# A change to a kernel

A Trainium2 kernel in raw Bass. Each change is traced through the code before it is run; then its result is given, and at the end why.

## The inputs

From the reference program:

~~~python
D_MODEL = 1024
BATCH = 1
SEQ = 256
DEPTH = 2
F32 = jnp.float32
RMS_EPS = 1e-6
NEG = -1e30
N_ATTN_HEADS = 8
ATTN_HEAD_DIM = 64
ATTN_WIDTH = N_ATTN_HEADS * ATTN_HEAD_DIM
REL_BUCKETS = 32
REL_MAX_DIST = 1024
SSD_HEADS = 24
SSD_HEAD_DIM = 64
SSD_INNER = SSD_HEADS * SSD_HEAD_DIM
SSD_GROUPS = 4
SSD_STATE = 128
SSD_CONV = 4
SSD_CHUNK = 128
SSD_XBC = SSD_INNER + 2 * SSD_GROUPS * SSD_STATE
SWA_KV_HEADS = 2
SWA_WINDOW = 128
SWA_BLOCK = 128
GDN_HEADS = 12
GDN_HEAD_DIM = 128
GDN_INNER = GDN_HEADS * GDN_HEAD_DIM
GDN_CONV = 4
GDN_CHUNK = 64
MOBA_BLOCK = 256
MOBA_TOPK = 3
MOBA_QBLOCK = 128
FFN_DIM = 2816
FFN_CONV = 3
MIX_WIDTH = SSD_INNER + ATTN_WIDTH
AB_SIZES = (SSD_INNER, SSD_XBC, SSD_HEADS, ATTN_WIDTH, SWA_KV_HEADS * ATTN_HEAD_DIM, SWA_KV_HEADS * ATTN_HEAD_DIM)
AB_COLS = sum(AB_SIZES)
AB_SPLITS = tuple(int(v) for v in np.cumsum(AB_SIZES)[:-1])
CD_COLS = sum(CD_SIZES)
CD_SPLITS = tuple(int(v) for v in np.cumsum(CD_SIZES)[:-1])
~~~

The reference program's inputs, by name, type and shape:

~~~text
x: float32 [1, 256, 1024]
c: float32 [1, 1024]
rel_bias: float32 [32, 8]
norm_w: float32 [2, 4, 1024]
ada_w: float32 [2, 1024, 6144]
ada_b: float32 [2, 6144]
ab_w_in: float32 [1, 1024, 4888]
ab_w_out: float32 [1, 2048, 1024]
ssd_conv_w: float32 [1, 4, 2560]
ssd_conv_b: float32 [1, 2560]
ssd_dt_bias: float32 [1, 24]
ssd_a_log: float32 [1, 24]
ssd_d: float32 [1, 24]
ssd_norm_w: float32 [1, 1536]
swa_sinks: float32 [1, 8]
cd_w_in: float32 [1, 1024, 7704]
cd_w_out: float32 [1, 2048, 1024]
gdn_conv_w: float32 [1, 4, 4608]
gdn_dt_bias: float32 [1, 12]
gdn_a_log: float32 [1, 12]
gdn_norm_w: float32 [1, 128]
ffn_w_up: float32 [2, 1024, 5632]
ffn_conv_w: float32 [2, 3, 5632]
ffn_conv_b: float32 [2, 5632]
ffn_w_down: float32 [2, 2816, 1024]
~~~

## The kernel

This version passes the check below. Parts that the changes do not touch are left out, as marked.

~~~python
from contextlib import ExitStack
import numpy as np
import concourse.bass as bass
from concourse import mybir
F32 = mybir.dt.float32
F32R = mybir.dt.float32r
ACT = mybir.ActivationFunctionType
ALU = mybir.AluOpType
AX = mybir.AxisListType
ds = bass.ds
P = 128
D_MODEL, SEQ = 1024, 256
DT = D_MODEL // P
NB = SEQ // P
AH, AD = 8, 64
SSD_H, SSD_P, SSD_G = 24, 64, 4
HPG = SSD_H // SSD_G
GH, GD, GC = 12, 128, 64
# ... lines 19 to 21 left out
XBC_T, ZT, GQ_T, MIX_T = 20, 12, 36, 16
# ... lines 23 to 30 left out
PARTS, UNITS = layout()
# ... lines 32 to 47 left out
BASE = 16
# ... lines 49 to 69 left out
    for lv in range(LEVELS):
# ... lines 71 to 90 left out
def build(nc, w_dram, ada_dram, x_dram, prm_dram, row_dram, cst_dram, bucket_dram, rel_dram, scratch, out_dram):
    with ExitStack() as ctx:
        sem = lambda name: ctx.enter_context(nc.semaphore(name))
        cursor = [-(-nc.sbuf_base // 32) * 32]
        def sb(name, shape, dt=F32, at=None):
            size = int(np.prod(shape[1:])) * 4
            off = cursor[0] if at is None else at
            t = nc.alloc_sbuf_tensor_at(name, [P] + list(shape[1:]), dt, offset=off)
            if at is None:
                cursor[0] += -(-size // 32) * 32
            return t
# ... lines 102 to 105 left out
        KB = 1024
# ... lines 107 to 119 left out
        at_hi, at_lo = region(22 * KB), region(22 * KB)
# ... lines 121 to 134 left out
        conv1 = sb("conv1", [P, GQ_T, SEQ], at=arena)
# ... lines 136 to 167 left out
        mmat = sb("mmat", [P, 2, 4, P], at=arena + 68 * KB)
        cexp = sb("cexp", [P, 2, 4, P], at=arena + 72 * KB)
# ... lines 170 to 178 stand in the diff
        group_inv = sb("group_inv", [P, 256], at=arena + 77 * KB)
        y_mix = sb("y_mix", [P, ZT, SEQ], at=arena)
        NS = NB * GH
        v_tok = sb("v_tok", [P, NB, GH, GD], at=arena + 48 * KB)
        k_tok = sb("k_tok", [P, NB, GH, GD], at=arena + 36 * KB)
        attn_t = sb("attn_t", [P, NS, GC], at=arena + 60 * KB)
        state = sb("state", [P, GH, GD], at=arena + 72 * KB)
        dec = sb("dec", [P, NS, GC], at=at_lo + 12 * KB)
        sys_t = sb("sys_t", [P, NS, GC], at=arena + 72 * KB)
# ... lines 188 to 196 stand in the diff
        q_sq = sb("q_sq", [P, 3, 2, SEQ], at=at_hi + 8 * KB)
        k_junk = sb("k_junk", [P, 4, GD], at=at_hi)
        resid = sb("resid", [P, 2, 2, 4, GD], at=at_hi)
        v_new = sb("v_new", [P, 2, 3, 4, GD], at=at_lo)
# ... lines 201 to 203 left out
        PB = [ctx.enter_context(nc.psum_tensor(f"proj{i}", [P, 512], F32)) for i in range(4)]
        AB = [ctx.enter_context(nc.psum_tensor(f"acc{i}", [P, 512], F32)) for i in range(4)]
        BANKS = PB + AB
        ada_ps = AB[3]
        def C(name, a=0, n=None, p0=0, p1=P):
            n = n or 128
            return cst[p0:p1, CST[name] + a:CST[name] + a + n]
# ... lines 211 to 231 left out
        d_high, d_rows = sem("ssd_high"), sem("ssd_rows")
        z_silu = sem("z_silu")
        dt_read, conv_first, conv_taps, conv_done = (sem(n) for n in ("dt_read", "conv_first", "conv_taps", "conv_done"))
        copied = sem("copied")
# ... lines 236 to 239 left out
        s_turned, s_copied, s_out, s_rounded, s_ready = (
            sem(n) for n in ("s_turned", "s_copied", "s_out", "s_rounded", "s_ready"))
# ... lines 242 to 249 left out
        b_mm, b_solved, b_moved = sem("block_mm"), sem("block_solved"), sem("block_moved")
        v_turned, v_copied, k_turned, k_copied = (sem(n) for n in ("v_turned", "v_copied", "k_turned", "k_copied"))
        g_cum_mm, g_cum, g_tail, g_tot = (sem(n) for n in ("gdn_cum_mm", "gdn_cum", "gdn_tail", "gdn_total"))
        g_decay_mm, g_diff, g_decay, g_gram_mm, g_gram = (
# ... lines 254 to 256 left out
        g_scaled = sem("gdn_scaled")
# ... lines 258 to 260 left out
        zeroed = sem("zeroed")
# ... lines 262 to 280 left out
        before = {n: max((m for m in freed if m < n and bank_id(m) == bank_id(n)), default=None) for n in freed}
# ... lines 282 to 311 left out
        def S(name, a=0, n=48, p0=0, p1=P):
            names.setdefault(name, len(names))
            assert len(names) <= 34
            return small[p0:p1, names[name], a:a + n]
        NORM_AT = {"y_ms": 0, "y_part": 4, "y_rms": 6, "y_inv": 8, "x_ms": 10, "x_rms": 12, "x_inv": 14, "root_table": 16, "x_part": 17}
        M = lambda name, a, n: S("norm", NORM_AT[name] + a, n)
        def bc(ap, *shape):
            return ap.broadcast_to(list(shape))
# ... lines 320 to 323 left out
        last_copy = {q: freed[PARTS[q][0] + PARTS[q][1] - 1][1] for q in ("k0", "v0", "z0", "k1", "v1", "z1")}
        O_BANK = (AB[3], PB[2])
        Y_BANK = (AB[2], AB[3], PB[2])
        POSTS = ("out0", "down0", "out1", "down1")
# ... lines 328 to 343 left out
        V_BANK = (PB[0], PB[1])
        OUT_STEPS = [(g, b) for g in range(GH // 4) for b in range(NB)]
# ... lines 346 to 352 stand in the diff
        block = ctx.enter_context(nc.Block())
        @block.sync
        def _(sp):
# ... lines 356 to 372 left out
            def stream(n0, end):
                if end - n0 >= 4:
                    with sp.Fori(0, (end - n0) // 4) as i:
                        for j in range(4):
                            load_w(n0 + j, i)
                for n in range(n0 + (end - n0) // 4 * 4, end):
                    load_w(n)
            def hankel_load(v):
                src = bass.AP(tensor=scratch.tensor, offset=v * 384, ap=[[1, P], [768, AH], [1, SEQ]])
                sp.dma_start(biases[v][:, :, :], src).then_inc(hankel_landed, 16)
# ... lines 383 to 417 left out
            sp.wait_ge(s_ready, 4)
# ... lines 419 to 471 left out
        def _(pe):
            def mm(out, a, b, start=True, stop=True):
                return pe.matmul(out, a, b, start=start, stop=stop, skip_group_check=True)
# ... lines 475 to 531 left out
            def turn_dt(layer):
                bank = banks[PARTS[f"dt{layer}"][0]]
# ... lines 534 to 537 left out
            def project(name, some=None, done=0):
                n0 = PARTS[name][0]
                def step(k, i, j):
                    if isinstance(k, int) and k < done:
                        return
                    n = n0 + j
                    if name == "up0" and isinstance(k, int) and k == 3:
                        pe.wait_ge(mods_read, 4)
                    if before[n] is not None:
                        s, at, per = freed[before[n]]
                        pe.wait_ge(s, 4 * per * i + at)
                    for a in range(2):
                        pe.wait_ge(w_split, 8 * i + 2 * n + a + 1)
                        hi, lo, _ = w_half(n, a)
                        for q in range(4):
                            t = 4 * a + q
                            for p_, (u, v) in enumerate(((hi, h_hi), (hi, h_lo), (lo, h_hi))):
                                last = mm(banks[n][:, 0:SEQ], u[:, q], v[:, t], t == 0 and p_ == 0, t == 7 and p_ == 2)
                        last.then_inc(w_used, 1)
                    if name[:-1] == "conv" and isinstance(k, int) and k == 1:
                        turn_dt(int(name[-1]))
                    ada_with(name, k)
                if some is None:
                    units(pe, name, step)
                else:
                    for k in some:
                        step(k, 0, k)
# ... lines 565 to 649 left out
            def attention(layer):
                n8 = AH * layer
                pe.wait_ge(conv_taps, 3 * (XBC_T + layer * GQ_T))
                pe.wait_ge(copied, last_copy[f"k{layer}"])
                if layer:
                    pe.wait_ge(g_decay, 6)
                for h in range(AH):
# ... lines 657 to 661 left out
                    mm(AB[h % 3][:, SEQ:SEQ + P], q_[:, P:2 * P], k_[:, 0:P]).then_inc(s_scored, 1)
# ... lines 663 to 674 left out
                else:
# ... lines 676 to 680 left out
                    pe.wait_ge(g_gram, 2)
                pe.wait_ge(copied, last_copy[f"v{layer}"])
                def values(t):
                    pe.wait_ge(s_copied, n8 + 2 * t + 2)
                    if t >= 2:
                        pe.wait_ge(s_ready, 4 * layer + t - 1)
                    for b, at, probs, first, end in ((0, 0, 2, True, True), (0, P, 0, True, False), (1, P, 1, False, True)):
                        for e in range(2):
                            h = 2 * t + e
                            c0 = AD * (h if layer else h // 4)
                            last = mm(O_BANK[t % 2][AD * e:AD * e + AD, at:at + P], att_v[:, b, c0:c0 + AD],
                                      backwards(probs_t[:, h % 4, probs * P:probs * P + P]), first, end)
                            if b:
                                last.then_inc(s_out, 1)
                for h in range(AH):
# ... lines 696 to 701 left out
                    if layer and h == 1:
                        pe.wait_ge(g_gram, 3)
                    if h in (2, 4, 6):
                        values(h // 2 - 1)
                    if layer and h == 1:
                        pe.wait_ge(g_gram, 4)
                        gram(2)
                    if layer == 0 and h == 3:
                        ada_quad(7)
# ... lines 711 to 720 stand in the diff
                if n >= 3:
                    pe.wait_ge(d_y, n - 2)
# ... lines 723 to 730 left out
            def ssd():
# ... lines 732 to 736 left out
                for m in range(7):
                    bank = item(m)
                    for q in range(4):
                        t, b = 4 * (m % 3) + q, m // 3
                        src = conv0[:, t, b * P:b * P + P] if m < 6 else conv0[:, 12 + q, 0:P]
# ... lines 742 to 744 left out
                for b in range(NB):
                    bank = item(7 + b)
# ... lines 747 to 765 left out
                def decay_rows(n):
# ... lines 767 to 769 left out
                    if n in (0, 6):
                        pe.wait_ge(d_rows, b + 1)
                    pick = bc(four[0:64, h0 // 4 + 2 * b:h0 // 4 + 2 * b + 1], 64, P)
                    mm(AB[n % 2][:, :], pick, cum_rows[0:64, b].rearrange("p a b -> p (a b)")).then_inc(d_decay_mm, 1)
# ... lines 774 to 831 left out
            def turn_values(n):
# ... lines 833 to 837 left out
                for q in range(4):
                    b, h = (4 * n + q) // GH, (4 * n + q) % GH
                    last = pe.transpose(AB[(n + 2) % 4][:, q * P:q * P + P], conv1[:, 24 + h, b * P:b * P + P], C("ident"))
                last.then_inc(v_turned, 1)
            def decay_sums():
# ... lines 843 to 860 stand in the diff
                        b, h = (8 * m + q) // GH, (8 * m + q) % GH
                        for j in range(2):
                            t = slice(b * P + j * GC, b * P + j * GC + GC)
                            last = mm(GRAM_BANK[2 * m + w][j * GC:j * GC + GC, q * GC:q * GC + GC], conv1[:, 12 + h, t],
                                      conv1[:, rhs + h, t])
                    last.then_inc(g_gram_mm, 1)
            def take_blocks():
                for q in range(4):
                    mm(BANKS[0][32 * q:32 * q + 32, :], C("pick", 0, 32), cst[:, 0:512])
                for c in range(BASE):
                    for q in range(4):
                        eye = C("ident").rearrange("p (j r) -> p j r", j=2)[:, :, BASE * q:BASE * q + BASE]
                        last = mm(BANKS[0][32 * q:32 * q + NS, 32 * c:32 * c + 32], sys_t[:, :, BASE * q + c], eye)
                last.then_inc(b_mm, 1)
            def return_blocks():
                pe.wait_ge(b_moved, 4)
                rows_ = block_rows.rearrange("p j q r c -> p (j q r) c")
                cols_ = block_cols.rearrange("p j q c r -> p (j q c) r")
                for u, bank in enumerate(BLOCK_BANKS):
                    if u == 4:
                        pe.wait_ge(b_solved, 5)
                    if u >= 6:
                        pe.wait_ge(b_moved, u - 1)
                    for i in range(4):
                        k = 4 * (u % 4) + i
                        src = (rows_ if u < 4 else cols_)[:, :, k]
# ... lines 887 to 907 stand in the diff
                            project("z1", some=(Z_WITH[lv, m],))
                        pe.wait_ge(i_y, 3 * lv + m + 1)
# ... lines 910 to 915 stand in the diff
                    c, g = SCAN[n]
                    if not c:
                        return
                    pe.wait_ge(c_state, 3 * (c - 1) + g + 1)
                    if n >= 4:
                        pe.wait_ge(c_resid, n)
                    if n >= 6:
                        pe.wait_ge(c_o, n - 5)
                    for q in range(4):
                        h = 4 * g + q
                        last = mm(BANKS[0][row_half(c), q * GD:q * GD + GD], conv1[:, 12 + h, c * GC:c * GC + GC], state[:, h])
                        mm(SCAN_O[n % 3][row_half(c + 1), q * GD:q * GD + GD], conv1[:, h, c * GC:c * GC + GC], state[:, h], q == 0, False)
                    last.then_inc(c_ks_mm, 1)
# ... lines 929 to 939 left out
                def solve_and_read(n, m):
                    if n < len(SCAN):
                        c, g = SCAN[n]
                        pe.wait_ge(c_resid, n + 1)
                        if n == 1:
                            pe.wait_ge(zeroed, 8)
                        if n >= 2:
                            pe.wait_ge(c_vnew, n - 1)
                    for q in range(4):
# ... lines 949 to 954 left out
                        if m >= 0:
                            c_, g_ = SCAN[m]
                            h = 4 * g_ + q
                            last = mm(SCAN_O[m % 3][row_half(c_ + 1), q * GD:q * GD + GD], attn_t[:, c_ // 2 * GH + h],
# ... lines 959 to 968 stand in the diff
                        solve_and_read(n - 1, n - 2)
                pe.wait_ge(c_o, 12)
                for n, (g, b) in enumerate(OUT_STEPS):
# ... lines 972 to 1067 left out
        def _(act):
            chain = [0]
            def link(ins):
                chain[0] += 1
                ins.then_inc(act_step, 1)
                act.wait_ge(act_step, chain[0])
# ... lines 1074 to 1078 left out
            def round_half(n, a, i=0):
# ... lines 1080 to 1087 left out
                hi, _, src = w_half(n, a)
                act.activation(hi, src, ACT.Copy).then_inc(w_rounded, 1)
            def stream(name, before=None, after=None, some=None):
                n0, cnt = PARTS[name]
                def step(k, i, j):
                    n = n0 + j
                    if name in POSTS:
                        if isinstance(k, int) and k >= cnt - 2:
                            return
                        round_half(n + 2, 0, i)
                        round_half(n + 2, 1, i)
                        if isinstance(k, int) and k == cnt - 3:
                            round_half(n + 3, 0)
                            round_half(n + 3, 1)
                        if isinstance(k, int) and k == (11 if cnt == MIX_T else 17):
                            gain_rows(POSTS.index(name))
                        return
                    round_half(n + 2, 0, i)
                    if n in FIRST:
                        round_half(n + 2, 1)
                    if before is not None:
                        act.wait_ge(w_used, 8 * i + 2 * n + 2)
                        act.nop(nofuse=True)
                        before(k, i, j, banks[n][:, 0:SEQ])
                    if n not in FIRST:
                        round_half(n + 2, 1, i)
                    if after is not None and j:
                        after(k - 1, i, j - 1)
                if some is None:
                    units(act, name, step)
                else:
                    for k in some:
                        step(k, 0, k)
                if after is not None:
                    after(cnt - 1, 0, cnt - 1)
            def conv(layer):
                dst, base = convs[layer], layer * XBC_T
                cnt = (XBC_T, GQ_T)[layer]
                def first(k, i, j, ps):
# ... lines 1127 to 1134 left out
            def up(layer):
                base = 2 * FT * layer
                def first(k, i, j, ps):
# ... lines 1138 to 1160 left out
            def post_norm(post):
                end = 2 * sum(PARTS[POSTS[post]])
# ... lines 1163 to 1219 left out
            def attention(layer):
# ... lines 1221 to 1245 left out
                for h in range(AH):
# ... lines 1247 to 1249 left out
                    act.activation(probs_t[:, h % 4], AB[h % 3][:, 0:384], ACT.Copy).then_inc(s_copied, 1)
# ... lines 1251 to 1261 left out
            def attention_out(layer, t):
                act.wait_ge(s_out, AH * layer + 2 * t + 2)
                act.activation(a_hi[:, 18 + t], O_BANK[t % 2][:, 0:SEQ], ACT.Copy).then_inc(s_rounded, 1)
# ... lines 1265 to 1273 left out
            def copy_z(k, i, j, ps):
                act.activation(zs[:, k], ps, ACT.Copy).then_inc(copied, 1)
            def z_to_silu(k, i, j, ps):
                act.activation(zs1[:, k], ps, ACT.Silu).then_inc(copied, 1)
            def silu_z():
                act.wait_ge(copied, last_copy["z0"])
                for g in range(4):
                    act.activation(zs[:, 3 * g:3 * g + 3], zs[:, 3 * g:3 * g + 3], ACT.Silu).then_inc(z_silu, 1)
            def ssd():
                flat = lambda ap: ap.rearrange("p a b -> p (a b)")
                def item(m, dst, width=512):
                    act.wait_ge(d_item_mm, m + 1)
                    act.activation(dst, AB[m % 4][:, 0:width], ACT.Copy).then_inc(d_item, 1)
# ... lines 1287 to 1295 left out
                act.activation(cum_t[0:64].rearrange("p a b -> p (a b)"), PB[2][0:64, P:3 * P], ACT.Copy).then_inc(d_high, 1)
# ... lines 1297 to 1331 left out
                for g in range(SSD_G):
                    stream("out0", some=(2 + g,))
                    act.wait_ge(d_mix, g + 1)
                    act.activation(a_hi[:, 3 * g:3 * g + 3], y_mix[:, 3 * g:3 * g + 3], ACT.Copy).then_inc(d_rounded, 1)
            def square(n):
                if n >= 3:
                    act.wait_ge(q_summed, n - 2)
                act.activation(q_sq[:, n % 3], conv1[:, 2 * n:2 * n + 2], ACT.Square).then_inc(q_sqd, 1)
# ... lines 1340 to 1346 left out
            def key_root():
                act.wait_ge(k_sqd, 24)
# ... lines 1349 to 1355 stand in the diff
            def decays(n):
                flat = lambda ap: ap.rearrange("p a b -> p (a b)")
                act.wait_ge(g_diff, n + 1)
                act.activation(flat(egc[:, 4 * n:4 * n + 4]), AB[n % 4][:, :], ACT.Exp)
                d_ = flat(dec[:, 4 * n:4 * n + 4])
# ... lines 1361 to 1380 stand in the diff
                        act.wait_ge(i_y_mm, 3 * lv + m + 1)
                        act.activation(flat(step_y[:, s8]), BANKS[m][:, :], ACT.Copy).then_inc(i_y, 1)
# ... lines 1383 to 1388 stand in the diff
                    if n >= 6:
                        act.wait_ge(o_sqd, 4 * n - 20)
                    for q in range(4):
                        act.activation(o_sq[r, g, q], bank[r, q * GD:q * GD + GD], ACT.Square,
                                       accum_out=S("o_rms", b * GH + 4 * g + q, 1, r.start, r.stop)).then_inc(o_sqd, 1)
                    act.activation(o_tok[r, b, 4 * g:4 * g + 4], bank[r, :].rearrange("p (a d) -> p a d", a=4),
                                   ACT.Copy).then_inc(c_o, 1)
# ... lines 1396 to 1398 left out
                for n, (g, b) in enumerate(OUT_STEPS):
# ... lines 1400 to 1402 left out
                    act.activation(a_hi[:, 4 * g:4 * g + 4, b * P:b * P + P], o_t[:, n % 3], ACT.Copy).then_inc(o_rounded, 1)
            def key0(k, i, j, ps):
# ... lines 1405 to 1407 left out
                last.then_inc(copied, 1)
            def values(k, i, j, ps):
                act.activation(v_rows[:, :], ps, ACT.Copy).then_inc(v0_copied, 1)
            def turned_values():
                act.wait_ge(v0_turned, 1)
                act.activation(att_v[:, :, 0:P], banks[PARTS["v0"][0]][:, SEQ:2 * SEQ].rearrange("p (b c) -> p b c", b=NB),
                               ACT.Copy).then_inc(copied, 1)
            def mixer(layer):
                stream(f"dt{layer}", lambda k, i, j, ps: act.activation(dt_rows[:, :], ps, ACT.Copy).then_inc(dt_copied, 1))
                conv(layer)
                query = lambda k, i, j, ps: act.activation(att_q[:, j], backwards(ps), ACT.Copy, scale=AD ** -0.5).then_inc(copied, 1)
# ... lines 1419 to 1479 left out
        def _(dve):
            chain = [0]
            def link(ins):
                chain[0] += 1
                ins.then_inc(dve_step, 1)
                dve.wait_ge(dve_step, chain[0])
            def fl(ap):
                return ap.rearrange("p a b -> p (a b)")
            def split_half(n, a, i=0):
                if n >= UNITS:
                    return
                hi, lo, src = w_half(n, a)
                dve.wait_ge(w_rounded, 8 * i + 2 * n + a + 1)
                dve.tensor_tensor(lo, src, hi.bitcast(F32), ALU.subtract).then_inc(w_split, 1)
            def ada_term(m, k, i=0):
                p = ada_group(m)
                count = len(ADA_GROUPS[p])
                dst, w, c_ = ada_buffer(p)[:, 0:count], ada_slots(m, count)[0][:, :, k], c_cols[:, k:k + 1]
# ... lines 1498 to 1573 left out
            def conv(layer):
                dst, base, cnt = convs[layer], layer * XBC_T, (XBC_T, GQ_T)[layer]
# ... lines 1576 to 1659 left out
            def unit_x(norm, b):
                dve.wait_ge(x_root, 2 * norm + b + 1)
                link(dve.reciprocal(M("x_inv", b, 1), M("x_rms", b, 1)))
                dve.tensor_scalar(diag[:, b], C("ident"), M("x_inv", b, 1), None, ALU.mult).then_inc(x_diag, 1)
            def pre_norm(norm, first_unit):
# ... lines 1665 to 1673 left out
                def rest(k):
# ... lines 1675 to 1679 left out
                    dve.tensor_tensor(h_lo[:, k], yr[:, k], h_hi[:, k].bitcast(F32), ALU.subtract).then_inc(h_ready, 1)
# ... lines 1681 to 1692 left out
            def attention(layer):
# ... lines 1694 to 1734 left out
                for t in range(4):
                    if layer:
# ... lines 1737 to 1742 stand in the diff
                n, heads = (48, SSD_H) if layer == 0 else (24, GH)
                link(dve.scalar_tensor_tensor(S("abs", 0, n), S("dtx", 0, n), -1.0, S("dtx", 0, n), ALU.mult, ALU.max))
                if layer == 0:
# ... lines 1746 to 1761 left out
                dve.scalar_tensor_tensor(two("da"), two("dt"), -1.0, a_, ALU.mult, ALU.mult).then_inc(gate_ready, 1)
            def ssd():
# ... lines 1764 to 1776 left out
                dve.tensor_tensor(S("tail", 0, 24), PB[2][:, 48:72], S("cum", 0, 24), ALU.subtract).then_inc(d_cum, 1)
                dve.wait_ge(d_tail, 1)
                dve.tensor_tensor(xd[:, :].rearrange("p (h d) -> p h d", h=24), xs_tok[:, 0].rearrange("p (h d) -> p h d", h=24),
                                  bc(S("tail", 0, 24).rearrange("p (h d) -> p h d", d=1), P, 24, 64), ALU.mult).then_inc(d_xd, 1)
                dve.wait_ge(d_high, 1)
                low = cum_t[32:64].rearrange("p a b -> p (a b)")
                link(dve.tensor_tensor(low, PB[2][32:64, P:3 * P], low.bitcast(F32), ALU.subtract))
                dve.tensor_copy(four[0:64], C("four", 0, 8, 0, 64))
                for b in range(NB):
                    dve.tensor_tensor(cum_rows[0:64, b], bc(cum_t[0:64, b:b + 1].bitcast(F32), 64, 4, P),
                                      bc(C("mod_four", 0, 4, 0, 64).rearrange("p (a t) -> p a t", t=1), 64, 4, P), ALU.mult).then_inc(d_rows, 1)
# ... lines 1788 to 1850 left out
            def mix_rest(g):
                dve.wait_ge(d_rounded, g + 1)
                for k in range(3 * g, 3 * g + 3):
                    dve.tensor_tensor(a_lo[:, k], y_mix[:, k], a_hi[:, k].bitcast(F32), ALU.subtract).then_inc(mix_ready, 1)
            stack = lambda ap, n: bc(ap.rearrange("p (s d) -> p s d", d=1), ap.shape[0], ap.shape[1], n)
            three = lambda bank: bank[:, :].rearrange("p (a d) -> p a d", a=8)
            def decay_sums():
                dve.wait_ge(g_cum_mm, 1)
                link(dve.tensor_copy(S("cum", 0, 24), PB[2][:, 0:24]))
# ... lines 1860 to 1872 stand in the diff
                b, h = 4 * n // GH, 4 * n % GH
                dve.tensor_tensor(k_tok[:, b, h:h + 4], AB[n % 4][:, :].rearrange("p (a d) -> p a d", a=4),
# ... lines 1875 to 1886 left out
            def decays(n):
                keep = bc(C("keep_chunk", 0, GC).rearrange("p (a d) -> p a d", a=1), P, 4, GC)
                dve.wait_ge(g_decay_mm, n + 1)
                ps = AB[n % 4][:, :].rearrange("p (a d) -> p a d", a=4)
                for j in range(2):
                    r = slice(j * GC, j * GC + GC)
                    last = dve.tensor_tensor(dec[r, 4 * n:4 * n + 4], ps[r, :, r], stack(S("cum", 4 * n, 4, r.start, r.stop), GC), ALU.subtract)
                link(last)
                dve.tensor_tensor(dec[:, 4 * n:4 * n + 4], dec[:, 4 * n:4 * n + 4], keep, ALU.min).then_inc(g_diff, 1)
# ... lines 1896 to 1906 stand in the diff
                    link(dve.tensor_tensor(tmp, bc(m_[:, :, below, k:k + 1], *shape), bc(block_inv[:, :, k:k + 1, cols], *shape), ALU.mult))
                    last = dve.tensor_tensor(block_inv[:, :, below, cols], block_inv[:, :, below, cols], tmp, ALU.subtract)
                    if k == BASE - 2:
# ... lines 1910 to 1917 stand in the diff
                    dve.tensor_copy(block_cols[r, :, q], block_inv[r].rearrange("p j r c -> p j c r")).then_inc(b_solved, 1)
            def systems(m):
                s8 = slice(8 * m, 8 * m + 8)
                dve.wait_ge(g_gram_mm, 2 * m + 1)
                dve.wait_ge(g_decay, min(6, 2 * m + 2))
                link(dve.tensor_tensor(sys_t[:, s8], three(GRAM_BANK[2 * m]), dec[:, s8], ALU.mult))
                link(dve.tensor_tensor(sys_t[:, s8], sys_t[:, s8], stack(S("beta", 8 * m, 8), GC), ALU.mult))
                dve.sem_inc(g_gram, 1)
# ... lines 1926 to 1935 stand in the diff
                        if lv:
                            dve.wait_ge(i_inv, m + 1)
                        else:
                            dve.wait_ge(i_z_mm, m + 1)
# ... lines 1940 to 1947 stand in the diff
                    if c == 0:
                        if n >= 2:
                            dve.wait_ge(c_tr_mm, n - 1)
                        dve.tensor_copy(resid[r, 0, n % 2], v_tok[r, b, 4 * g:4 * g + 4]).then_inc(c_resid, 1)
                    else:
                        dve.wait_ge(c_ks_mm, n - 2)
                        dve.tensor_tensor(resid[r, c % 2, n % 2], v_tok[r, b, 4 * g:4 * g + 4],
                                          BANKS[0][r, :].rearrange("p (a d) -> p a d", a=4), ALU.subtract).then_inc(c_resid, 1)
                def values(n):
                    c, g = SCAN[n]
                    b, r = c // 2, slice((c % 2) * GC, (c % 2) * GC + GC)
                    dve.wait_ge(c_tr_mm, n + 1)
                    dve.tensor_tensor(v_new[r, c % 2, g], BANKS[2 + n % 2][r, :].rearrange("p (a d) -> p a d", a=4),
                                      stack(S("beta", b * GH + 4 * g, 4, r.start, r.stop), GD), ALU.mult).then_inc(c_vnew, 1)
                def states(n):
                    c, g = SCAN[n]
                    if c == 3:
                        return
                    b, j = c // 2, c % 2
                    dve.wait_ge(c_u_mm, n + 1)
                    if c == 0:
                        dve.tensor_copy(state[:, 4 * g:4 * g + 4], BANKS[6 + n % 2][:, :].rearrange("p (a d) -> p a d", a=4)).then_inc(c_state, 1)
                        return
                    for q in range(4):
                        h = 4 * g + q
                        last = dve.scalar_tensor_tensor(state[:, h], state[:, h], S(f"tot{j}", b * GH + h, 1),
                                                        BANKS[6 + n % 2][:, q * GD:q * GD + GD], ALU.mult, ALU.add)
# ... lines 1975 to 1987 stand in the diff
                    t = slice(b * P, b * P + P)
                    dve.tensor_tensor(a_lo[:, 4 * g:4 * g + 4, t], o_t[:, n % 3], a_hi[:, 4 * g:4 * g + 4, t].bitcast(F32),
                                      ALU.subtract).then_inc(o_split, 1)
# ... lines 1991 to 1993 left out
                def scale(n):
                    g, b = OUT_STEPS[n]
                    o = o_tok[:, b, 4 * g:4 * g + 4]
                    dve.tensor_tensor(o, o, stack(S("o_inv", b * GH + 4 * g, 4), GD), ALU.mult).then_inc(o_scaled, 1)
# ... lines 1998 to 2002 left out
                dve.wait_ge(copied, last_copy["z1"])
# ... lines 2004 to 2020 left out
            def mixer(layer):
# ... lines 2022 to 2026 left out
                if layer:
                    for k in range(4):
# ... lines 2029 to 2031 left out
                        elif k == 1:
                            decay_sums()
# ... lines 2034 to 2040 stand in the diff
                            keys(4)
                            keys(5)
                        else:
# ... lines 2044 to 2095 left out
        def _(pool):
            def off_blocks(lv, m):
                s8 = slice(8 * m, 8 * m + 8)
# ... lines 2099 to 2122 stand in the diff
            for m in range(3):
                pool.wait_ge(i_y_mm, m + 1)
                off_blocks(1, m)
            pool.wait_ge(i_zt_mm, 3 * LEVELS)
            for j in range(2):
                pool.memset(resid[row_half(1 - j), j], 0.0).then_inc(zeroed, 1)
def unit_columns(w, first, count, width=P):
# ... lines 2130 to 2135 left out
def kernel(**inputs):
# ... lines 2137 to 2148 left out
        both = np.stack([unit_columns(w, 0, FT), unit_columns(w, FT * P, FT)], axis=2)
# ... lines 2150 to 2170 left out
    scratch = nc.dram_tensor("bias_scratch", (AH, 2, 384), F32).ap()
# ... lines 2172 to 2176 left out
~~~

## The check

Each version is built for the chip and then run in the instruction-level simulator with its race detector on. The run must end, and the outputs must be finite and agree with the reference within bounds. A version can fail by a data race, a semaphore race, a deadlock, NaN or inf, wrong values, a read of memory that it has not written, or a refusal by the build. The simulator fills memory that was never written with NaN and refuses most reads of bytes that still belong to an earlier tile.

## Change 1, to the kernel above

~~~diff
--- before.py
+++ after.py
@@ -170,9 +170,6 @@
         cum_t = sb("cum_t", [P, NB, P], F32R, at=extra + 1 * KB)
         cum_rows = sb("cum_rows", [P, NB, 4, P], F32R, at=extra + 2 * KB)
         four = sb("four", [P, 8], F32R, at=extra + 6 * KB)
-        chunk_t = sb("chunk_t", [P, P], F32R, at=at_hi + 2 * KB)
-        chunk_rows = sb("chunk_rows", [P, 4, P], F32R, at=at_hi + 2 * KB + 512)
-        chunk_four = sb("chunk_four", [P, 8], F32R, at=at_hi + 4 * KB + 512)
         y_ssd = sb("y_ssd", [P, ZT, SEQ], at=at_lo)
         y_sq = sb("y_sq", [P, 4, 3, SEQ], at=arena + 64 * KB)
         group_rms = sb("group_rms", [P, 256], at=arena + 76 * KB)
@@ -188,9 +185,9 @@
         inv = sb("inv", [P, NS, GC], at=at_hi + 12 * KB)
         step_y = sb("step_y", [P, NS, GC], at=at_hi)
         inv_t = sb("inv_t", [P, NS, GC], at=at_lo + 12 * KB)
-        block_inv = sb("block_inv", [P, 2, BASE, BASE], at=at_lo + 8 * KB)
-        block_tmp = sb("block_tmp", [P, 2, BASE, BASE], at=at_lo + 10 * KB)
-        block_rows = sb("block_rows", [P, 2, 4, BASE, BASE], at=at_lo)
+        block_inv = sb("block_inv", [P, 2, BASE, BASE], at=at_lo)
+        block_tmp = sb("block_tmp", [P, 2, BASE, BASE], at=at_lo + 2 * KB)
+        block_rows = sb("block_rows", [P, 2, 4, BASE, BASE], at=at_lo + 4 * KB)
         block_cols = sb("block_cols", [P, 2, 4, BASE, BASE], at=at_hi)
         off = sb("off", [P, NS, GC], at=arena + 66 * KB)
         egc = sb("egc", [P, NS, P], at=extra)
@@ -346,7 +343,9 @@
         GRAM_BANK = (AB[0], AB[1], AB[3], PB[3], PB[0], PB[3])
         SCAN_O = (PB[1], AB[0], AB[1])
         BLOCK_BANKS = [BANKS[i] for i in (1, 2, 3, 4, 5, 0, 1, 2)]
-        Z_WITH = {(0, 0): 9, (0, 2): 10, (1, 0): 11}
+        block_dst = lambda t, u: t.rearrange("p n (q c) -> p c q n", c=BASE)[:, 4 * (u % 4):4 * (u % 4) + 4]
+        block_src = lambda bank: bank[:, :].rearrange("p (c q n) -> p c q n", c=4, q=4)[:, :, :, 0:NS]
+        Z_WITH = {(0, 0): 7, (0, 1): 8, (0, 2): 9, (1, 0): 10}
         row_half = lambda c: slice(c % 2 * GC, c % 2 * GC + GC)
         DIFF_ON_DVE = (2, 5, 8, 11)
         SCAN = [(c, g) for c in range(SEQ // GC) for g in range(GH // 4)]
@@ -711,10 +710,14 @@
                     if layer == 0 and h == 5:
                         project("z0", some=(3,))
                         ada_turn(7)
+                    if layer and h == 5:
+                        pe.wait_ge(g_gram, 6)
+                        take_blocks()
                     if layer and h in (3, 5, 7):
                         project("z1", some=(h // 2,))
                 values(AH // 2 - 1)
-                pe.wait_ge(s_ready, 4 * (layer + 1))
+                if layer == 0:
+                    pe.wait_ge(s_ready, 4)
             def ssd_outputs(n):
                 b, h0 = n // 6, 4 * (n % 6)
                 pe.wait_ge(d_mmat, n + 1)
@@ -843,18 +846,16 @@
                 pe.wait_ge(gate_ready, 2)
                 either = [bc(C("same_chunk", j * GC, 1), P, P) for j in range(2)]
                 for q, summed in enumerate([C("triu_chunk"), C("same_chunk")] + either):
-                    mm(PB[2][:, 24 * q:24 * q + 24], summed, S("da", 0, 24))
-                for r in (0, 32):
-                    last = mm(PB[2][r:r + 32, P:2 * P], S("da", 0, 32), C("triu_chunk"))
+                    last = mm(PB[2][:, 24 * q:24 * q + 24], summed, S("da", 0, 24))
                 last.then_inc(g_cum_mm, 1)
             def decays(n):
                 if n < 4:
                     pe.wait_ge(v_copied, n + 3)
                 else:
                     pe.wait_ge(g_decay, n - 3)
-                pe.wait_ge(d_rows, NB + 1)
-                mm(AB[n % 4][:, :], bc(chunk_four[0:64, n:n + 1], 64, P),
-                   chunk_rows[0:64].rearrange("p a b -> p (a b)")).then_inc(g_decay_mm, 1)
+                for q in range(4):
+                    last = mm(AB[n % 4][:, q * P:q * P + P], bc(S("da", 4 * n + q, 1), P, P), C("triu_chunk"))
+                last.then_inc(g_decay_mm, 1)
             def gram(m):
                 for w, rhs in ((0, 12), (1, 0)):
                     for q in range(8):
@@ -887,21 +888,21 @@
                         last = pe.transpose(bank[:, i * P:i * P + P], src, C("ident"))
                     last.then_inc(b_mm, 1)
             def gdn():
-                pe.wait_ge(g_gram, 6)
-                take_blocks()
-                for k in range(4, 8):
-                    project("z1", some=(k,))
+                project("z1", some=(4,))
+                pe.wait_ge(s_ready, 8)
+                project("z1", some=(5,))
                 s_, at, _ = freed[PARTS["z1"][0] + 3]
                 pe.wait_ge(s_, at)
                 return_blocks()
-                project("z1", some=(8,))
+                project("z1", some=(6,))
                 for lv in range(LEVELS):
                     for m in range(3):
                         pe.wait_ge(i_off, 3 * lv + m + 1)
                         if lv:
                             pe.wait_ge(i_inv, m + 1)
                         else:
-                            pe.wait_ge(b_moved, 12)
+                            pe.wait_ge(b_moved, 8)
+                            pe.wait_ge(b_solved, 7 + m)
                         stacks(BANKS[m], off, inv, m).then_inc(i_y_mm, 1)
                     for m in range(3):
                         if (lv, m) in Z_WITH:
@@ -910,6 +911,7 @@
                         if not lv:
                             stacks(BANKS[3 + m], inv_t, step_y, m).then_inc(i_z_mm, 1)
                         stacks(BANKS[m], step_y, inv_t, m).then_inc(i_zt_mm, 1)
+                project("z1", some=(11,))
                 pe.wait_ge(i_inv, 3 * LEVELS)
                 pe.wait_ge(g_scaled, 4)
                 def states(n):
@@ -959,10 +961,11 @@
                                       v_new[:, c_ % 2, g_, q], not c_, True)
                             if q == 3:
                                 last.then_inc(c_o_mm, 1)
-                pe.wait_ge(copied, last_copy["z1"])
                 for n in range(len(SCAN) + 2):
                     if n < len(SCAN):
                         states(n)
+                    if n == 2:
+                        pe.wait_ge(copied, last_copy["z1"])
                     if n >= 2:
                         update(n - 2)
                     if n >= 1:
@@ -1349,7 +1352,6 @@
                 act.activation(S("k_len", 0, 24), S("k_sum", 0, 24), ACT.Sqrt, bias=EPS).then_inc(k_root, 1)
             def tails():
                 act.wait_ge(g_cum, 1)
-                act.activation(chunk_t[0:64], PB[2][0:64, P:2 * P], ACT.Copy).then_inc(d_high, 1)
                 act.activation(S("tail", 0, 24), S("tail", 0, 24), ACT.Exp).then_inc(g_tail, 1)
                 for j in range(2):
                     act.activation(S(f"tot{j}", 0, 24), S(f"tot{j}", 0, 24), ACT.Exp).then_inc(g_tot, 1)
@@ -1361,20 +1363,17 @@
                 act.activation(d_, d_, ACT.Exp).then_inc(g_decay, 1)
             def gdn():
                 flat = lambda ap: ap.rearrange("p a b -> p (a b)")
-                for k in (4, 5, 6):
-                    stream("z1", z_to_silu, some=(k,))
-                act.wait_ge(zeroed, 1)
+                stream("z1", z_to_silu, some=(4,))
+                act.wait_ge(zeroed, 5)
                 act.wait_ge(b_solved, 1)
                 for q in range(4):
                     r = slice(32 * q, 32 * q + 32)
                     act.activation(block_rows[r, :, q], block_inv[r], ACT.Copy).then_inc(b_moved, 1)
-                stream("z1", z_to_silu, some=(7,))
-                for u, bank in enumerate(BLOCK_BANKS):
+                stream("z1", z_to_silu, some=(5,))
+                for u, bank in enumerate(BLOCK_BANKS[0:4]):
                     act.wait_ge(b_mm, u + 2)
-                    dst = (inv if u < 4 else inv_t).rearrange("p n (q c) -> p c q n", c=BASE)[:, 4 * (u % 4):4 * (u % 4) + 4]
-                    src = bank[:, :].rearrange("p (c q n) -> p c q n", c=4, q=4)[:, :, :, 0:NS]
-                    act.activation(dst, src, ACT.Copy).then_inc(b_moved, 1)
-                stream("z1", z_to_silu, some=(8,))
+                    act.activation(block_dst(inv, u), block_src(bank), ACT.Copy).then_inc(b_moved, 1)
+                stream("z1", z_to_silu, some=(6,))
                 for lv in range(LEVELS):
                     for m in range(3):
                         s8 = slice(8 * m, 8 * m + 8)
@@ -1383,6 +1382,7 @@
                     for m in range(3):
                         if (lv, m) in Z_WITH:
                             stream("z1", z_to_silu, some=(Z_WITH[lv, m],))
+                stream("z1", z_to_silu, some=(11,))
                 for n, (c, g) in enumerate(SCAN):
                     b, r, bank = c // 2, row_half(c + 1), SCAN_O[n % 3]
                     act.wait_ge(c_o_mm, n + 1)
@@ -1737,6 +1737,8 @@
                         stream("z1", some=(t,))
                     dve.wait_ge(s_rounded, 4 * layer + t + 1)
                     dve.tensor_tensor(a_lo[:, 18 + t], O_BANK[t % 2][:, 0:SEQ], a_hi[:, 18 + t].bitcast(F32), ALU.subtract).then_inc(s_ready, 1)
+                    if layer and t:
+                        invert_blocks(5 * t - 5, 5 * t)
                     if layer == 0 and t < 2:
                         stream("z0", some=(2 + t,))
             def gates(layer):
@@ -1860,13 +1862,6 @@
                 for j in range(2):
                     dve.tensor_copy(S(f"tot{j}", 0, 24), PB[2][:, 48 + 24 * j:72 + 24 * j])
                 dve.tensor_tensor(S("tail", 0, 24), PB[2][:, 24:48], S("cum", 0, 24), ALU.subtract).then_inc(g_cum, 1)
-            def chunk_sums():
-                dve.wait_ge(d_high, 2)
-                low = chunk_t[32:64]
-                link(dve.tensor_tensor(low, PB[2][32:64, P:2 * P], low.bitcast(F32), ALU.subtract))
-                link(dve.tensor_copy(chunk_four[0:64], C("four", 0, 8, 0, 64)))
-                dve.tensor_tensor(chunk_rows[0:64], bc(chunk_t[0:64].bitcast(F32).rearrange("p (a b) -> p a b", a=1), 64, 4, P),
-                                  bc(C("mod_four", 0, 4, 0, 64).rearrange("p (a t) -> p a t", t=1), 64, 4, P), ALU.mult).then_inc(d_rows, 1)
             def keys(n):
                 dve.wait_ge(g_tail, 1)
                 dve.wait_ge(k_sqd, 4 * n + 4)
@@ -1896,11 +1891,11 @@
             def query_lengths():
                 dve.wait_ge(q_summed, 6)
                 dve.tensor_scalar(S("o_eps", 0, 24), PB[3][:, 96:120], EPS_COL, EPS_COL * GD, ALU.add, ALU.mult).then_inc(q_read, 1)
-            def invert_blocks():
+            def invert_blocks(first, end):
                 m_ = BANKS[0][:, :].rearrange("p (r j c) -> p j r c", r=BASE, j=2)
                 dve.wait_ge(b_mm, 1)
-                dve.wait_ge(zeroed, 5)
-                for k in range(BASE - 1):
+                dve.wait_ge(zeroed, 3)
+                for k in range(first, end):
                     below, cols = slice(k + 1, BASE), slice(0, k + 1)
                     shape = (P, 2, BASE - 1 - k, k + 1)
                     tmp = block_tmp[:, :, below, cols]
@@ -1910,8 +1905,8 @@
                         last.then_inc(b_solved, 1)
                     else:
                         link(last)
-                    if k in (6, 10):
-                        stream("z1", some=(4 + (k > 6),))
+            def transposed_blocks():
+                dve.wait_ge(zeroed, 5)
                 dve.wait_ge(b_solved, 1)
                 for q in range(4):
                     r = slice(32 * q, 32 * q + 32)
@@ -1926,10 +1921,20 @@
                 dve.wait_ge(g_gram_mm, 2 * m + 2)
                 dve.tensor_tensor(attn_t[:, s8], three(GRAM_BANK[2 * m + 1]), dec[:, s8], ALU.mult).then_inc(g_gram, 1)
             def gdn():
-                invert_blocks()
-                for k in (6, 7, 8):
-                    stream("z1", some=(k,))
-                dve.wait_ge(b_moved, 12)
+                def scale_chunks(first, b):
+                    t = conv1[:, first:first + GH, b * P:b * P + P]
+                    dve.tensor_tensor(t, t, egc[:, b * GH:b * GH + GH], ALU.mult).then_inc(g_scaled, 1)
+                transposed_blocks()
+                stream("z1", some=(4,))
+                for u in range(4, 8):
+                    dve.wait_ge(b_mm, u + 2)
+                    dve.tensor_copy(block_dst(inv_t, u), block_src(BLOCK_BANKS[u])).then_inc(b_solved, 1)
+                stream("z1", some=(5,))
+                scale_chunks(GH, 0)
+                stream("z1", some=(6,))
+                scale_chunks(0, 0)
+                dve.wait_ge(b_moved, 8)
+                dve.wait_ge(b_solved, 9)
                 for lv in range(LEVELS):
                     for m in range(3):
                         s8 = slice(8 * m, 8 * m + 8)
@@ -1940,8 +1945,11 @@
                             dve.tensor_tensor(inv[:, s8], inv[:, s8], three(BANKS[3 + m]), ALU.subtract)
                         dve.wait_ge(i_zt_mm, 3 * lv + m + 1)
                         dve.tensor_tensor(inv_t[:, s8], inv_t[:, s8], three(BANKS[m]), ALU.subtract).then_inc(i_inv, 1)
-                        if (lv, m) in Z_WITH:
-                            stream("z1", some=(Z_WITH[lv, m],))
+                        if not lv:
+                            stream("z1", some=(7 + m,))
+                    if not lv:
+                        scale_chunks(GH, 1)
+                        scale_chunks(0, 1)
                 def residual(n):
                     c, g = SCAN[n]
                     b, r = c // 2, slice((c % 2) * GC, (c % 2) * GC + GC)
@@ -1975,13 +1983,15 @@
                     last.then_inc(c_state, 1)
                 dve.wait_ge(g_tot, 2)
                 dve.wait_ge(zeroed, 6)
-                for n in range(len(SCAN) + 2):
-                    if n >= 2:
-                        values(n - 2)
+                residual(0)
+                residual(1)
+                stream("z1", some=(10,))
+                stream("z1", some=(11,))
+                for n in range(2, len(SCAN) + 2):
+                    values(n - 2)
                     if n < len(SCAN):
                         residual(n)
-                    if n >= 2:
-                        states(n - 2)
+                    states(n - 2)
                 def o_rest(n):
                     g, b = OUT_STEPS[n]
                     dve.wait_ge(o_rounded, n + 1)
@@ -2034,7 +2044,6 @@
                         elif k == 3:
                             for n in range(4):
                                 keys(n)
-                            chunk_sums()
                     for k in range(4):
                         stream("k1", some=(k,))
                         if k == 0:
@@ -2099,24 +2108,18 @@
                 mask = C("level", lv * GC, GC).rearrange("p (a d) -> p a d", a=1).broadcast_to([P, 8, GC])
                 pool.tensor_tensor(off[:, s8], sys_t[:, s8], mask, ALU.mult).then_inc(i_off, 1)
             pool.wait_ge(s_scored, 2 * AH)
-            pool.memset(block_rows[:, :, :, :, :], 0.0).then_inc(zeroed, 1)
-            for m in range(2):
+            flat = block_inv.rearrange("p j r c -> p j (r c)")
+            pool.memset(flat[:, :, :], 0.0).then_inc(zeroed, 1)
+            pool.wait_ge(zeroed, 1)
+            for j in range(2):
+                pool.memset(flat[:, j, 0:BASE * BASE:BASE + 1], 1.0).then_inc(zeroed, 1)
+            for m in range(3):
                 pool.wait_ge(g_gram, 2 * m + 1)
                 off_blocks(0, m)
             pool.wait_ge(s_turned, 2 * AH)
             pool.memset(block_cols[:, :, :, :, :], 0.0).then_inc(zeroed, 1)
             pool.wait_ge(s_out, 2 * AH)
-            flat = block_inv.rearrange("p j r c -> p j (r c)")
-            pool.memset(flat[:, :, :], 0.0).then_inc(zeroed, 1)
-            pool.wait_ge(zeroed, 3)
-            for j in range(2):
-                pool.memset(flat[:, j, 0:BASE * BASE:BASE + 1], 1.0).then_inc(zeroed, 1)
-            pool.wait_ge(g_gram, 5)
-            off_blocks(0, 2)
-            pool.wait_ge(g_gram_mm, 6)
-            for first, b in ((12, 0), (0, 0), (12, 1), (0, 1)):
-                t = conv1[:, first:first + GH, b * P:b * P + P]
-                pool.tensor_tensor(t, t, egc[:, b * GH:b * GH + GH], ALU.mult).then_inc(g_scaled, 1)
+            pool.memset(block_rows[:, :, :, :, :], 0.0).then_inc(zeroed, 1)
             pool.wait_ge(s_ready, 8)
             pool.wait_ge(b_mm, 9)
             pool.memset(v_new[:, :, :, :, :], 0.0).then_inc(zeroed, 1)
~~~

### Trace

1. Hunks in order.
 - `chunk_t/rows/four` go.
 - `block_inv` moves to at_lo+0, `block_tmp` to +2 KB, `block_rows` to +4 KB.
 - `block_dst/block_src` lambdas arrive; `Z_WITH` becomes 7, 8, 9, 10.
 - PE attention runs `take_blocks()` at h==5 and drops the closing `s_ready` 8 in layer 1.
 - `decay_sums`/`decays` use `da` and `triu_chunk` directly.
 - PE `gdn` is reordered; the wait for the last z1 copy moves to n==2.
 - ACT copies u 0..3 only, with new z1 units.
 - DVE inverts inside attention, copies u 4..7, and scales conv1 (`g_scaled`).
 - Pool is renumbered on `zeroed` and no longer scales.

2. Bytes. `block_inv` is 2·16·16·4 = 2 KB (0–2), `block_tmp` 2–4, `block_rows` 8 KB (4–12). `dec` and `inv_t` take 12–18, and `a_lo[:, 18+t]` lies beyond if a_lo starts at at_lo. Could attention still own 0–2 when Pool zeroes it after `s_scored` 16? The old `block_rows` covered 0–8 and was zeroed after the same wait, and the old inverse at 8–12 waited for `s_out` 16. New `block_rows`, reaching 8–12, is zeroed after `s_out` 16. Each byte keeps at least its former release condition; the attention layout itself is left out.

3. `zeroed` counts. Pool now gives 1 for `block_inv`, 2 and 3 for the ones, 4 for `block_cols`, 5 for `block_rows`, 6 for `v_new`, 7 and 8 for `resid`. DVE inversion waits 3, `transposed_blocks` 5, ACT 5, residual 6, PE 8. Each number names the needed memset. `v_new` (0–12) waits `b_mm` 9; that follows `b_moved` 4 and `b_solved` 5, the last reads of `block_inv`, and the PE reads of `block_rows`.

4. Decay matmul. The stationary is `bc(S("da", 4n+q, 1), P, P)`, the moving is `triu_chunk`: out[m,i] = Σ da[p]·triu[p,i], the same sum in every row. For n=0, columns 0–511 of AB[0] are covered by four q; n=5, q=3 reads da column 23 of 24. Four starts in one bank each clear bits but not data, as the Trainium skill's PSUM page says, and none accumulates later. `gate_ready` 2 in `decay_sums` orders the da write.

5. Does dropping `d_rows` ≥ NB+1 free AB[0..3] too early, since it came after DVE `keys(0..3)`? Values go to AB[(n+2)%4], keys to AB[n%4]: six keys fill ring places 0–5, six values 6–11, decays start at 12. `v_copied, n+3` for n=0 names value 2, in AB[0], a later tenant than keys 0 and 4. Old `decays(0)` never waited for keys(4) by `d_rows` either. The waits in `turn_values` are left out; the ring agrees. `d_high` and `d_rows` have no orphaned waits: layer 0 uses only `d_high` 1 and `b + 1`.

6. `take_blocks` at h==5 writes PB[0]. Its last printed tenant is gram(2), w=0, read by `systems(2)` before `g_gram` 6, which PE awaits; `sys_t` is complete then too. Can `g_gram` 6 come? gram(2) is issued at h==1. DVE must reach `systems(2)` before its t loop; that call is in left-out lines, and the printed t loop holds none. Were it placed after attention, PE and DVE would wait for each other. Nothing printed says so. The z1 units 0–3 also have hidden banks; that unit 3 is not PB[0] is likely.

7. DVE t loop. t=1 needs `s_rounded` 6, from `values(1)` at PE h==4; then `invert_blocks(0, 5)` needs `b_mm` 1 from h==5. PE reaches h==5 without s_ready beyond earlier needs: values(2) waits `4 + 1`=5, values(3) waits 6, both increments issued before inversion starts. Ranges 0–5, 5–10, 10–15 cover 15 steps; k=14 gives `b_solved` 1, and links chain the others.

8. Which unit does DVE `stream(k)` split? Its body is hidden. In the old code PE projected unit 9 before `i_zt_mm` 1, while DVE streamed 9 after it, so stream(k) must split ahead; k+1 is taken. Then project 5 needs stream 4, placed before the copies that wait for return_blocks. Project 6 needs stream 5, after the copies, and return_blocks needs no DVE stream. At level 0: project 7 needs stream 6; 8 needs stream 7 (after `i_zt_mm` 1); 9 needs stream 8; at level 1, 10 needs stream 9. Project 11 needs stream 10, which follows residual(0), residual(1) and `zeroed` 6 only. ACT rounds k+2, so stream 9 on ACT supplies 11. No cycle.

9. return_blocks. u=4 waits `b_solved` 5; u=6 reuses BANKS[1] with `b_moved` 5 (u=0 copied); u=7 reuses BANKS[2] with 6. u=5 reuses PB[0] after inversion, which `b_moved` 4 implies. DVE copies give `b_solved` 6..9, ACT stops at `b_moved` 8. First stacks wait `7 + m`: m=0 writes BANKS[0], u=5 → 7; m=1, BANKS[1], u=6 → 8; m=2, BANKS[2], u=7 → 9. The second loop reads all of `inv_t` after 9, and BANKS[5] (u=4) was released at 6. DVE itself waits `b_moved` 8 and `b_solved` 9 before updating.

10. Copy operands: source [P,4,4,24] fp32 from one PSUM input, destination steps 1, 16, 64 in SBUF. The patterns equal the former ACT ones. `inv_t` overwrites `dec`, whose readers were earlier DVE systems and whose ACT writer was awaited through `g_decay` 6.

11. Does project 4 before `s_ready` 8 hit a bank still being read? values(3) awaited `s_copied` 16, so AB[0..2] are free; only AB[3] and PB[2] need s_ready 7 and 8. Old units 4–7 ran before return_blocks with only unit 3 awaited, which leaves banks 6 and 7, AB[2] and AB[3], as their plausible homes. Unit 4 in AB[2] and 5 in AB[3] would be safe; the bank list is left out, so the opposite parity is a residual risk.

12. Scaling on DVE: `systems(2)` waited `g_gram_mm` 6 and `g_decay` 6, so PE has finished reading unscaled conv1 and `egc` is complete. Four increments reach `g_scaled` 4, awaited by PE before the scan. Both slices are [P,12,128], starting at partition 0.

13. Scan start. BANKS[6+n%2] is first written by `update(0)` at n==2, after the z1 copy wait. Earlier `states` and `solve_and_read` touch banks 0–5. ACT stream 11 precedes its scan loop, so the copy arrives. DVE order values, residual, states is unchanged for n≥2.

14. Pool `off_blocks(0, 2)` runs earlier, writing arena 70–72 KB after `g_gram` 5 but before `s_out`. The overlap is with nothing printed (`attn_t` ends at 66, `sys_t` begins at 72). DVE needs no later Pool count for g_gram, so no cycle.

15. Forecast: no fault follows from printed lines. The riskiest new access is DVE filling `inv_t` while PE reuses the same banks, closed by `pe.wait_ge(b_solved, 7 + m)`. The remaining doubt is a bank conflict from unit 4 or a hidden `systems(2)` position; a pass is likelier.

Verdict before the run: it passes the check (chance of passing: 77 in 100).

### Result

The version passed the check. It also gave the right result on a Trainium2 chip.

## Why change 1 passed

A near version failed with a data race:

~~~text
PsumBankConflict: PSUM bank conflict (core 0): PE WRITE(proj0) and the earlier DVE READ(proj0) both use PSUM bank 0, partitions 0-31, and nothing orders them: the earlier instruction is DVE instruction #1148 and engine PE is only synchronized with DVE instructions through #1146.
Prior Instruction I-10641 : DVE TensorCopy wait:S[block_mm]>=7 out=[dt.float32@inv_t_125_set+4:[[1536, 128], [1, 4], [16, 4], [64, 24]]] in=[dt.float32@proj0_set:[[512, 128], [32, 16], [1, 24]]]  update:S[block_solved]++1
[cut]
~~~

From that version to this one:

~~~diff
--- before.py
+++ after.py
@@ -903,4 +903,5 @@
                         else:
                             pe.wait_ge(b_moved, 8)
+                            pe.wait_ge(b_solved, 7 + m)
                         stacks(BANKS[m], off, inv, m).then_inc(i_y_mm, 1)
                     for m in range(3):
@@ -909,5 +910,4 @@
                         pe.wait_ge(i_y, 3 * lv + m + 1)
                         if not lv:
-                            pe.wait_ge(b_solved, 9)
                             stacks(BANKS[3 + m], inv_t, step_y, m).then_inc(i_z_mm, 1)
                         stacks(BANKS[m], step_y, inv_t, m).then_inc(i_zt_mm, 1)
~~~

The easiest break is the reuse of BANKS[0] (`proj0`). `BLOCK_BANKS` puts u = 5 there, and `gdn` now drains u 4..7 on DVE with `dve.tensor_copy(block_dst(inv_t, u), block_src(BLOCK_BANKS[u])).then_inc(b_solved, 1)`. PE's first `stacks(BANKS[m], off, inv, m)` writes the same bank at m = 0.

`b_solved` counts 1 from the inversion, 2..5 from `transposed_blocks`, and 6..9 for u = 4..7. So `pe.wait_ge(b_solved, 7 + m)` waits for u = 5, 6, 7, exactly the last readers of BANKS[0], [1], [2]. After m = 2 PE has seen 9, so the later `inv_t` reads are covered too.

The near version had only `pe.wait_ge(b_solved, 9)`, after those first stacks. Its message names the DVE copy waiting on `block_mm` >= 7 (u + 2, so u = 5), reading `proj0` and raising `block_solved`, against an unordered PE write of `proj0`; that this write is the m = 0 stacks is likely, as the message names no PE instruction.

The deciding rule is in the message: two engines' accesses to one PSUM bank and partitions must be ordered. The Trainium skill's PSUM page says a collision on a chip raises an error and can return wrong data; no run of the near version on a chip is shown.

The trace in hindsight. Step 9 decided it: u = 5, 6, 7 map to BANKS[0], [1], [2] and counts 7, 8, 9, which recount correctly.

Step 3 is false in "Each number names the needed memset": `transposed_blocks` writes `block_cols`, whose memset is count 4, and its wait for 5 is one more than it needs; no fault follows.

Step 8 is false in "`zeroed` 6 only": `dve.wait_ge(g_tot, 2)` and the level loop's waits also precede stream 10; no cycle follows.

Step 14 is false in "The overlap is with nothing printed": 70–72 KB lies inside `mmat` (68–72) and `y_sq` (64–76). Both belong to the layer 0 SSD part.

Steps 5, 6, 8 and 11 rested on left-out lines: the `turn_values` waits, the place of `systems(2)`, the lead of DVE `stream`, the banks of units 4 and 5. The pass settles steps 6 and 8 against deadlock, and shows no flagged conflict for 5 and 11 in the simulator.

To carry over. When PSUM copies move to another engine and semaphore, recount that semaphore for each bank's last reader and check that the first matmul reusing that bank, not only the later reader of the copied data, waits for it.
